# A change to a kernel

A Trainium2 kernel in raw Bass. Each change is traced through the code before it is run; then its result is given, and at the end why.

## The inputs

From the reference program:

~~~python
D_MODEL = 1024
BATCH = 1
SEQ = 256
DEPTH = 2
N_MIXERS = 2
N_A = (DEPTH + 1) // 2
N_B = DEPTH // 2
EPS = 1e-6
A_HEADS = 4
A_DQK = D_MODEL // 8
A_DV = D_MODEL // 4
A_CHUNK = 64
A_TOK = 2 * A_HEADS * A_DQK + 2 * A_HEADS * A_DV + 2 * A_HEADS
B_HEADS = 16
B_KV_HEADS = 2
B_GROUP = B_HEADS // B_KV_HEADS
B_HD = D_MODEL // 16
B_WINDOW = 128
B_BLOCK = 128
B_TOK = (B_HEADS + 2 * B_KV_HEADS) * B_HD
ROT_DIM = B_HD // 4
ROPE_THETA = 500000.0
N_MEM = 256
M_HEADS = 4
M_HD = D_MODEL // 8
M_Q = M_HEADS * M_HD
A_IN = A_TOK + M_Q
B_IN = B_TOK + M_Q
A_OUT = A_HEADS * A_DV + M_Q
B_OUT = B_HEADS * B_HD + M_Q
D_FF = 256 * ((8 * D_MODEL // 3 + 255) // 256)
DEPTH_2 = 1
CHUNK = 64
SSD_EXPAND = 2
SSD_INNER = SSD_EXPAND * D_MODEL
SSD_HEAD_DIM = 64
SSD_HEADS = SSD_INNER // SSD_HEAD_DIM
SSD_GROUPS = 4
SSD_HPG = SSD_HEADS // SSD_GROUPS
SSD_STATE = 128
SSD_CONV = 4
SSD_XBC = SSD_INNER + 2 * SSD_GROUPS * SSD_STATE
SCONV_DIM = D_MODEL
SCONV_K = 3
def setup_inputs(seed=0):
    out = dict(first_inputs(seed))
    for name, value in second_inputs(seed + 1).items():
        if name != "x":
            out[name + "_2"] = value
    return out
def setup_inputs(seed=0):
    import zlib
    import numpy as np
    out = dict(_drawn_inputs(seed))
    spreads = {}
    factors = {'mem_norm_g': 8.0,
     'ffn2_norm_g': 2.892,
     'xa_q_norm_g': 8.0,
     'xa_k_norm_g': 8.0,
     'a_h_norm_g': 3.782,
     'b_q_norm_g': 8.0,
     'b_k_norm_g': 8.0,
     'b_sinks': 200.0,
     'ssd_conv_b_2': 30.692,
     'norm_mix_w_2': 3.495,
     'd_skip_2': 57.0,
     'ssd_norm_w_2': 41.845,
     'norm_ffn_w_2': 5.353}
    for name, (base, spread) in spreads.items():
        noise = np.random.default_rng([zlib.crc32(name.encode()), seed]).standard_normal(out[name].shape)
        drawn = base * np.exp(spread * noise) if base else spread * noise
        out[name] = __import__('jax').numpy.asarray(drawn.astype(out[name].dtype))
    for name, factor in factors.items():
        out[name] = (out[name] * factor).astype(out[name].dtype)
    return out
~~~

## The kernel

This version passes the check below. Parts that the changes do not touch are left out, as marked.

~~~python
from contextlib import ExitStack
import concourse.bass as bass
import numpy as np
from concourse import mybir
F32 = mybir.dt.float32
F32R = mybir.dt.float32r
I32 = mybir.dt.int32
ALU = mybir.AluOpType
ACT = mybir.ActivationFunctionType
AXX = mybir.AxisListType.X
P = 128
T = 256
D = 1024
# ... lines 14 to 16 left out
RING = 3
UNIT = 2048
EPS = 1e-6
# ... lines 20 to 25 left out
SETS = {"lnexp": "natural_log_exp_and_others", "silu": "silu_and_others", "exp": "exp_and_others"}
# ... lines 27 to 34 left out
    def at(self, step):
        return self.known[step] if self.known else 1
def plan_units():
    first, opens = {}, []
    def add(name, pattern):
        first[name] = len(opens)
        opens.extend(c == "g" for c in pattern)
# ... lines 42 to 64 left out
def build(nc, a, out, known=None):
    U, OPENS = plan_units()
    NU = len(OPENS)
    fills = [sum(OPENS[v] for v in range(u + 1) if v % RING == u % RING) for u in range(NU)]
    counts = {e: Count((known or {}).get(e)) for e in ("vec", "act", "pe", "pool", "root")}
    vec, act_, pe_, pool_, root_ = (counts[e] for e in ("vec", "act", "pe", "pool", "root"))
    with ExitStack() as ctx:
        def sb(name, shape, dt=F32):
            return ctx.enter_context(nc.sbuf_tensor(name, shape, dt))
        def sem(name):
            return ctx.enter_context(nc.semaphore(name))
        w_raw = sb("w_raw", [P, RING, UNIT])
        w_hi = sb("w_hi", [P, RING, UNIT], F32R)
        w_lo = sb("w_lo", [P, RING, UNIT], F32R)
# ... lines 79 to 81 left out
        y_hi = sb("y_hi", [P, 16, T], F32R)
        y_lo = sb("y_lo", [P, 16, T], F32R)
        rstd = sb("rstd", [P, T])
        r2 = sb("r2", [P, T])
        norms = sb("norms", [P, 12])
        ssq, rn_v, rn_y, rn_t, rcol = norms[:, 0:4], norms[:, 4:6], norms[:, 6:8], norms[:, 8:10], norms[:, 10:12]
        ident = sb("ident", [P, P])
        ones = sb("ones", [P, P])
        cols = sb("cols", [P, 3, P])
# ... lines 91 to 103 left out
        small = sb("small", [P, 64])
# ... lines 105 to 107 left out
        ps = ctx.enter_context(nc.psum_tensor("ps", [P, 8, 512], F32))
        STAT = 7
# ... lines 110 to 113 left out
        rows = tiles(KB(44, 1.5), P)
        pos = KB(39, 1).bitcast(I32)
        sq_out = tiles(KB(0, 8), D)
        gate_s, h_s = tiles(KB(8, 2)), tiles(KB(10, 2))
        memin = tiles(KB(24, 8), D)
        fin_gain, x_gain, yout = KB(12, 4), tiles(KB(16, 8), D), tiles(KB(24, 8), D)
        w_landed = [sem(f"w_landed{s}") for s in range(RING)]
        w_rounded = sem("w_rounded")
        w_split = sem("w_split")
        w_used = sem("w_used")
# ... lines 124 to 130 stand in the diff
        fin_loaded = sem("fin_loaded")
        x_new = sem("x_new")
        xh_ready, xl_ready = sem("xh_ready"), sem("xl_ready")
        squared, stat_done = sem("squared"), sem("stat_done")
        rs_vec, rs_act = sem("rs_vec"), sem("rs_act")
        ffn_gu, ffn_silu, ffn_h, ffn_ht, ffn_hh, ffn_hl = (sem(n) for n in ("ffn_gu", "ffn_silu", "ffn_h", "ffn_ht", "ffn_hh", "ffn_hl"))
        vec_done, act_done, pe_done, pool_done = (sem(n) for n in ("vec_done", "act_done", "pe_done", "pool_done"))
        def g_src(w, c):
            v = w.rearrange("(k p) c -> p k c", p=P)[:, :, bass.ds(c, 256)]
            return v[:, 0:4], v[:, 4:8]
# ... lines 141 to 143 left out
        FFNS = [(a["ffn1_w_in"][0], a["ffn1_w_in"][0], FF, a["ffn1_w_out"][0]), (a["ffn2_w_in"][0], a["ffn2_w_in"][0], FF, a["ffn2_w_out"][0]),
                (a["ffn1_w_in"][1], a["ffn1_w_in"][1], FF, a["ffn1_w_out"][1]), (a["ffn2_w_in"][1], a["ffn2_w_in"][1], FF, a["ffn2_w_out"][1]),
                (a["w_gate_2"][0], a["w_up_2"][0], 0, a["w_down_2"][0])]
        def gu_src(f, half, i):
            gate, up, at, _ = FFNS[f]
# ... lines 149 to 153 left out
        vec_rows = []
# ... lines 155 to 172 left out
        vector("b_q", a["b_q_norm_g"], 1)
        vector("b_k", a["b_k_norm_g"], 1)
        vector(tuple(f"sconv_w{k}" for k in range(3)), m128(a["sconv_w_2"][0]), 24)
# ... lines 176 to 182 stand in the diff
        PHASES = [("mem", "mem", None), ("ffn0", "ffn0", None), ("mixa", "mix0", 0.5), ("ffn1", "ffn1", 1.0),
                  ("ffn2", "ffn2", 0.5), ("mixb", "mix1", 0.5), ("ffn3", "ffn3", 1.0), ("ssd", "ssd", 0.5),
                  ("ffn4", "ffn4", 0.5),
                  ("final", "final", 1.0)]
        MIXES = [p[0] for p in PHASES if not p[0].startswith("ffn")]
# ... lines 188 to 200 stand in the diff
            return (4 + (U[{"ssd": "dt"}.get(name, name)] + 2) % RING, STAT)[k // 2 % 2]
        def block_of(n, k):
            return ps[:, turn_bank(n, k), (k % 2) * T:(k % 2) * T + T]
        def normed_of(n):
            return (xg_hi, xg_lo) if n else (y_hi, y_lo)
        nth = {int(p[0][3:]): k for k, p in enumerate(q for q in PHASES if q[0].startswith("ffn"))}
# ... lines 207 to 274 left out
        def bank(u):
            return 4 + u % RING
        def wide(ap, n=2):
            return ap.unsqueeze(1).broadcast_to([ap.shape[0], n, ap.shape[1]])
# ... lines 279 to 288 stand in the diff
                    sp.wait_ge(w_split, u - RING + 1 + 6 * i)
                raw = w_raw[:, u % RING, :]
                for j, part in enumerate(src):
                    if split_cols:
# ... lines 293 to 299 stand in the diff
                    for half in range(2):
                        load(v + half, gu_src(f, half, i), n, split_cols=True)
                gate_up(u, 0)
                for i in (1, 2):
                    gate_up(u + 3 * i - 1, i)
                    load(u + 3 * i + 1, down_src(f, i - 1))
                if f == 4:
                    sp.dma_start(fin_gain, a["final_norm_w_2"].partition_broadcast(P)).then_inc(fin_loaded, 16)
                with sp.Fori(0, (NI - 3) // 2) as n:
                    for j in range(2):
                        i, v = 3 + j, u + 8 + 3 * j
                        gate_up(v, 2 * n + i, n)
# ... lines 312 to 318 stand in the diff
                for j in range(2):
                    sp.dma_start(gate_bias[:, j:j + 1], a["a_gate_b"][0][4 * j:4 * j + 4].unsqueeze(1)).then_inc(loaded, 16)
                for dst, src in ((dt_bias, a["dt_bias_2"]), (a_log, a["a_log_2"])):
                    sp.dma_start(dst, src[0].unsqueeze(1)).then_inc(loaded, 16)
                for dst, src in ((sinks[:, :], a["b_sinks"]), (d_all, a["d_skip_2"]), (pos, a["positions"])):
                    sp.dma_start(dst, src[0].partition_broadcast(P)).then_inc(loaded, 16)
# ... lines 325 to 331 stand in the diff
            def mixa():
                for j, c in enumerate([A_GATES] + [256 * k for k in range(12)][:4] + [D + 256 * k for k in range(4)]
                                      + [A_TOK, A_TOK + 256] + [2 * D + 256 * k for k in range(4)]):
                    load(U["mixa"] + j, g_src(a["a_w_in"][0], c))
                for j in range(6):
                    load(U["mixa_out"] + j, d_src(a["a_w_out"][0], 256 * j))
# ... lines 338 to 342 left out
            def ssd():
# ... lines 344 to 364 left out
                for j in range(4):
                    load(U["sproj"] + j, g_src(a["w_sconv_proj_2"][0], 256 * j))
                for j in range(4):
                    load(U["w_o"] + j, d_src(a["w_o_2"][0], 256 * j))
            for name, _, _ in PHASES:
                if name.startswith("ffn"):
# ... lines 371 to 384 stand in the diff
            pool.memset(rows[:, :, :], 0.0).then_inc(pool_done, pool_("rows 0"))
            pool.memset(ones[:, :], 1.0).then_inc(pool_done, pool_("ones"))
            pool.memset(ident[:, :], 0.0).then_inc(pool_done, pool_("ident 0"))
            pool.wait_ge(pool_done, pool_.at("ident 0"))
            pool.affine_select(out=ident[:, :], in_=ident[:, :], compare_op=ALU.not_equal, fill=1.0, base=0,
                               pattern=[[-1, P]], channel_multiplier=1).then_inc(pool_done, pool_("ident"))
            def fill(dst, name, steps):
                pool.memset(dst, 0.0).then_inc(pool_done, pool_(name + " 0"))
                for j, (view, value, base, pattern, compare) in enumerate(steps):
                    pool.wait_ge(pool_done, pool_.at(f"{name} {j}"))
# ... lines 395 to 431 left out
            def ssd():
                def squares(i):
                    pool.wait_ge(act_done, act_.at(f"S zsq {i}"))
                    if i < 4:
                        pool.wait_ge(pool_done, pool_.at(f"S s {(7, 15, 15, 23)[i]}"))
# ... lines 437 to 439 left out
                    pool.tensor_tensor(s_zsq[:, i % 4], z[:, 0], z[:, 1], ALU.add).then_inc(pool_done, pool_(f"S zsq {i}"))
# ... lines 441 to 443 left out
                    for i in {14: (0,), 15: (1,), 18: (2, 3), 21: (4, 5), 22: (6, 7)}.get(c, ()):
                        squares(i)
# ... lines 446 to 461 stand in the diff
                for k in range(4 * half_, 4 * half_ + 4):
                    act.wait_ge(turned, 2 * n + half_ + 1)
# ... lines 464 to 470 stand in the diff
                    act.wait_ge(x_new, 4 * (n - 2) + tt + 3)
                act.activation(sq_out[:, tt], (x if n else memin)[:, tt], ACT.Square, accum_out=ssq[:, tt:tt + 1]).then_inc(squared, 1)
            def norm(n, gain, u):
                round_(u + 1)
                high(n, gain, 0)
                round_(u + 2)
# ... lines 477 to 486 stand in the diff
                act.activation(y, y, ACT.Exp, scale=-0.5).then_inc(rs_act, 1)
            def ffn(f, n, gain):
                u = U[f"ffn{f}"]
                if f:
                    norm(n, gain, u)
# ... lines 492 to 537 left out
                    step(u + 8 + 6 * (bodies - 1), NI - 2, 1)
                    step(u + 11 + 6 * (bodies - 1), NI - 1, 0)
            def mem(n, gain):
# ... lines 541 to 559 stand in the diff
                for j in range(2):
                    evacuated(u + j)
                    q = xq[:, 2 * j:2 * j + 2]
                    act.activation(xsq[:, 2 * j:2 * j + 2], q, ACT.Square).then_inc(act_done, act_(f"{tag} xsq {j}"))
                    act.activation(q, q, ACT.Identity, scale=gain_qk[:, layer:layer + 1]).then_inc(act_done, act_(f"{tag} xq {j}"))
            def mem_exps(tag, p):
                act.wait_ge(vec_done, vec.at(f"{tag} m -max"))
                for h in range(4):
                    for tt in range(2):
                        c = 2 * h + tt
                        act.activation(p[:, c], ps[:, h, tt * T:tt * T + T], ACT.Exp, scale=m_r[:, c:c + 1], bias=m_stat[:, c:c + 1],
                                       accum_out=m_sum[:, c:c + 1]).then_inc(act_done, act_(f"{tag} m exp {c}"))
# ... lines 572 to 580 left out
            def mixa(n, gain):
# ... lines 582 to 625 left out
                def tanh(j):
                    evacuated(u + 11 + j)
                    act.activation(a_o[:, 2 * j:2 * j + 2], a_o[:, 2 * j:2 * j + 2], ACT.Tanh,
                                   scale=0.5).then_inc(act_done, act_(f"A tanh {j}"))
                def high(j):
                    act.wait_ge(vec_done, vec.at(f"A y {j}"))
                    act.activation(y_hi[:, 2 * j:2 * j + 2], a_h[:, 2 * j:2 * j + 2], ACT.Copy).then_inc(act_done, act_(f"A hi {j}"))
# ... lines 633 to 648 left out
            def mixb(n, gain):
# ... lines 650 to 681 left out
                def exps(b):
                    act.wait_ge(vec_done, vec.at(f"B sink {b}"))
                    for h in range(4 * b, 4 * b + 4):
                        for blk, (lo, hi) in enumerate(BLOCKS):
                            s = b_s[:, h % 8, lo:hi]
                            act.activation(s, s, ACT.Exp, scale=b_r[:, blk, h:h + 1], bias=b_stat[:, 1, h, blk:blk + 1],
                                           accum_out=b_stat[:, 2, h, blk:blk + 1]).then_inc(act_done, act_(f"B exp {h} {blk}"))
# ... lines 689 to 713 left out
            def ssd(n, gain):
# ... lines 715 to 729 left out
                def tap(c, at):
                    q = 2 * (c % 2)
                    evacuated(U["bc"] + at)
                    for t in range(2):
                        act.activation(s_cv[:, q + t], s_in[:, q + t], ACT.Identity, scale=col("conv_w3", conv_tile(c) + t),
                                       bias=col("conv_b", conv_tile(c) + t)).then_inc(act_done, act_(f"S tap {c} {t}"))
# ... lines 736 to 744 left out
                def exps(j):
                    use("exp")
                    for h in range(4 * j, 4 * j + 4):
                        if h % 2 == 0:
                            act.wait_ge(vec_done, vec.at(f"S seg {h}"))
                            for i in (h, h + 1):
                                act.activation(s_e[:, i % 6, P:2 * P], half(i % 4 // 2, i)[:, P:], ACT.Exp,
                                               bias=bias_col[:, 64 + i:65 + i]).then_inc(act_done, act_(f"S e {i} 1"))
# ... lines 753 to 794 left out
                for j in range(4):
# ... lines 796 to 802 left out
                    for t in range(2):
                        act.activation(tiles(sc_v[:, q])[:, t], tiles(sc_prod[:, q])[:, t], ACT.Identity,
                                       scale=col("sconv_w2", 2 * j + t)).then_inc(act_done, act_(f"S stap {j} {t}"))
                conv_high(3)
                for j in range(4):
                    round_(U["sproj"] + j + 2)
                    act.wait_ge(vec_done, vec.at(f"S merged {j}"))
                    act.activation(xg_hi[:, 2 * j:2 * j + 2], s_merged[:, 2 * j:2 * j + 2], ACT.Copy).then_inc(act_done, act_(f"S mhi {j}"))
                for j in range(3):
                    round_(U["w_o"] + j + 2)
            def branch_gate(g, name, j):
                evacuated(U[name] + j)
                act.activation(g, g, ACT.Tanh, scale=0.5).then_inc(act_done, act_(f"S {name} {j}"))
            def z_square(i):
                act.wait_ge(vec_done, vec.at(f"S yz {i}"))
                act.activation(s_z[i], s_x[:, 2 * i:2 * i + 2], ACT.Square).then_inc(act_done, act_(f"S zsq {i}"))
            def high_tiles(ks):
# ... lines 820 to 826 stand in the diff
                    ffn(int(name[3:]), n, gain)
# ... lines 828 to 842 stand in the diff
            def split(u, i=0):
                if isinstance(i, int) and u + 6 * i >= NU:
                    return
                s = u % RING
# ... lines 847 to 852 stand in the diff
                    dve.wait_ge(xh_ready, 8 * n + (k | 1) + 1)
                    dve.scalar_tensor_tensor(out=xl[:, k], in0=block_of(n, k), scalar=col(gain, k),
                                             in1=xh[:, k].bitcast(F32), op0=ALU.mult,
                                             op1=ALU.subtract).then_inc(xl_ready, 1)
            def add(n, factor, u, j):
                tt, h = quarters(n)[j]
                xc = x[:, tt, 512 * h:512 * h + 512]
                if j < 3:
                    dve.wait_ge(acc_ready, 3 * (n - 2) + j + 1)
                else:
                    dve.wait_ge(w_used, u)
                dve.scalar_tensor_tensor(out=xc, in0=quarter(tt, h), scalar=factor, in1=xc,
                                         op0=ALU.mult, op1=ALU.add).then_inc(x_new, 1)
            def norm(n, gain, factor, u):
# ... lines 867 to 873 left out
            def root(*args, **kw):
                for _ in root_steps(*args, **kw):
                    pass
            def root_steps(result, stat, v, y, t, scale, eps=EPS, name=None):
# ... lines 878 to 886 left out
                dve.wait_ge(rs_vec, 4 * k + 2)
                dve.scalar_tensor_tensor(out=t, in0=t, scalar=-0.5, in1=v, op0=ALU.mult,
                                         op1=ALU.mult).then_inc(rs_vec, 1)
                yield
                dve.wait_ge(rs_vec, 4 * k + 3)
                dve.scalar_tensor_tensor(out=result, in0=t, scalar=1.5, in1=y, op0=ALU.add,
                                         op1=ALU.mult).then_inc(rs_vec, 1)
                dve.wait_ge(rs_vec, 4 * k + 4)
            def token_root(n):
                dve.wait_ge(squared, 2 * n + 2)
# ... lines 897 to 902 stand in the diff
            def evac(dst, u, i=0, scale=1.0, r=None):
                dve.wait_ge(w_used, u + 1 + 6 * i)
                dve.scalar_tensor_tensor(out=dst, in0=tiles(ps[:, bank(u), :]), scalar=scale, in1=wide(rstd[:, :] if r is None else r),
                                         op0=ALU.mult, op1=ALU.mult).then_inc(drained[u % RING], 1)
            def ffn(f, n, gain, factor):
# ... lines 908 to 951 left out
                if peel:
                    step(u + 8 + 6 * (bodies - 1), NI - 2, 1)
# ... lines 954 to 977 stand in the diff
                r = KB(48, 4)
                dve.wait_ge(vec_done, vec.at("M ksum"))
# ... lines 980 to 990 left out
            def rope_angles():
# ... lines 992 to 997 left out
                for j, shift in ((1, 0.0), (0, 0.25)):
# ... lines 999 to 1008 left out
                    src = ang
                    for k, c in enumerate((c1, c2, c3)):
# ... lines 1011 to 1013 left out
                        src = rope[:, j]
# ... lines 1015 to 1039 left out
            def mixa(n, gain, factor):
# ... lines 1041 to 1061 left out
                one = ones[0:4, 0:1].broadcast_to([4, T])
# ... lines 1063 to 1155 left out
                        dve.tensor_tensor(b_s[:, h % 8], ps[:, BANK["S", h], 0:384], window[:, :], ALU.add).then_inc(vec_done, vec(f"B s {h}"))
# ... lines 1157 to 1426 left out
            def low_a(j):
                dve.wait_ge(act_done, act_.at(f"A hi {j}"))
                dve.tensor_tensor(y_lo[:, 2 * j:2 * j + 2], a_h[:, 2 * j:2 * j + 2], y_hi[:, 2 * j:2 * j + 2].bitcast(F32),
                                  ALU.subtract).then_inc(vec_done, vec(f"A lo {j}"))
# ... lines 1431 to 1437 left out
            dve.memset(pair_rows[:, :], 0.0).then_inc(vec_done, vec("pair_rows 0"))
            dve.wait_ge(vec_done, vec.at("pair_rows 0"))
# ... lines 1440 to 1446 stand in the diff
                    ffn(int(name[3:]), n, gain, factor)
                elif name != "final":
# ... lines 1449 to 1475 stand in the diff
            def block_passes(dst, wsl, w_at, xh, xl, start, stop, inc=None):
                s = wsl
                hi, lo = w_hi[:, s, w_at:w_at + P], w_lo[:, s, w_at:w_at + P]
                pe.matmul(dst, hi, xh, start=start, stop=False, skip_group_check=True)
# ... lines 1480 to 1502 stand in the diff
                    if ready and n == 0:
                        ready(k)
                    last = block_passes(ps[:, b, n * T:n * T + T], s, k * 256 + off, xh[:, kt0 + k],
                                        xl[:, kt0 + k], opens and n == 0 and k == 0, k == 7)
                last.then_inc(w_used, 1)
            def gate_up(u, half_, it=0, norm=None, first=None):
                s = u % RING
                pe.wait_ge(w_split, u + 1 + 6 * it)
                for tt in range(2):
                    if first is not None:
                        pe.wait_ge(ffn_h, first + tt)
                    for k in range(4):
# ... lines 1515 to 1517 left out
                        tok = slice(tt * P, tt * P + P)
# ... lines 1519 to 1521 left out
                    if norm is not None and norm > 1 and half_ == 0 and tt == 0:
                        turn(norm, 2)
                        turn(norm, 3)
                last.then_inc(w_used, 1)
            def d_unit(u, it=0, Y=None, y0=0, start=False, norm=None, hidden=None):
                s = u % RING
                yh, yl = Y or (y_hi, y_lo)
# ... lines 1529 to 1534 stand in the diff
                    if norm is not None and j < 3:
                        last.then_inc(acc_ready, 1)
                    if norm is not None and norm < len(PHASES) - 1 and j in (1, 2):
                        turn(norm, j - 1)
                    if hidden and j == 1:
                        hidden()
                last.then_inc(w_used, 1)
            def turn(n, j):
                tt, h = QUARTERS[j]
                if n > 1:
                    pe.wait_ge(x_new, 4 * (n - 2) + j + 1)
                for k in range(4 * h, 4 * h + 4):
                    last = pe.transpose(block_of(n, k)[:, tt * P:tt * P + P], (x if n else memin)[:, tt, k * P:k * P + P], ident[:, :])
                if tt:
                    last.then_inc(turned, 1)
            def token_row(n):
                pe.wait_ge(rs_vec, root_.at(f"norm {n}") + 3)
                for tt in range(2):
                    last = pe.matmul(ps[:, STAT, tt * P:tt * P + P], rcol[:, tt:tt + 1].broadcast_to([P, P]), ident[:, :], start=True, stop=True)
                last.then_inc(stat_done, 1)
            def ffn(f, n):
# ... lines 1556 to 1583 left out
                        gate_up(u + 8 + 3 * j, 0, b)
                        gate_up(u + 9 + 3 * j, 1, b)
                        down(u + 10 + 3 * j, 2 * b + 2 + j, j, b, hidden=lambda: hidden(2 * b + 3 + j))
# ... lines 1587 to 1604 stand in the diff
                    last = pe.matmul(ps[:, h // 2, (h % 2) * T:(h % 2) * T + T], ones[:, :], tiles(KB(40, 4))[:, h],
                                     start=True, stop=True)
                last.then_inc(pe_done, pe_("M ksum"))
                g_unit(u + 3, X=(y_hi, y_lo))
# ... lines 1609 to 1832 left out
            def ssd(n):
# ... lines 1834 to 1898 left out
                for j in range(4):
                    k = U["aproj"] + 2 * j
                    pe.wait_ge(vec_done, vec.at("S lo 7"))
                    g_unit(k, X=(y_hi, y_lo))
                    pe.wait_ge(vec_done, vec.at("S lo 15"))
                    g_unit(k + 1, X=(y_hi, y_lo), kt0=8, into=k, opens=False)
                for j in range(12):
                    g_unit(U["sconv"] + j)
                for j in range(4):
                    g_unit(U["sproj"] + j, X=(y_hi, y_lo), ready=lambda k: pe.wait_ge(vec_done, vec.at(f"S slo {k // 2}")))
                for j in range(4):
# ... lines 1910 to 1921 stand in the diff
                    ffn(int(name[3:]), n)
                elif name != "final":
                    {"mem": mem, "mixa": mixa, "mixb": mixb, "ssd": ssd}[name](n)
# ... lines 1925 to 1930 left out
def kernel(**inputs):
# ... lines 1932 to 1940 left out
    _, marks = program(None)
    nc, _ = program(marks)
    return run_bass_kernel_spmd(nc, [arrays], core_ids=[0]).results[0]["out_0_dram"]
~~~

## The check

Each version is built for the chip and then run in the instruction-level simulator with its race detector on. The run must end, and the outputs must be finite and agree with the reference within bounds. A version can fail by a data race, a semaphore race, a deadlock, NaN or inf, wrong values, a read of memory that it has not written, or a refusal by the build. The simulator fills memory that was never written with NaN and refuses most reads of bytes that still belong to an earlier tile.

## Change 1, to the kernel above

~~~diff
--- before.py
+++ after.py
@@ -124,7 +124,9 @@
         drained = [sem(f"drained{b}") for b in range(RING)]
         loaded = sem("loaded")
         gain_loaded = sem("gain_loaded")
-        x_loaded, mem_loaded = sem("x_loaded"), sem("mem_loaded")
+        x_loaded, mem_loaded = sem("x_loaded"), [sem(f"mem_loaded{h}") for h in range(2)]
+        half_landed = [sem(f"half_landed{u}") for u in range(2)]
+        half_rounded, half_split = sem("half_rounded"), sem("half_split")
         stored = sem("stored")
         acc_ready = sem("acc_ready")
         turned = sem("turned")
@@ -176,7 +178,8 @@
         vector(tuple(f"conv_w{k}" for k in range(4)), m128(a["ssd_conv_w_2"][0]), 96, 1)
         vector("conv_b", r128(a["ssd_conv_b_2"][0]), 24, 1)
         vector("ssd_norm", r128(a["ssd_norm_w_2"][0]), 16, 2)
-        N_SMALL = sum(P // v[1].shape[1] for v in vec_rows[1:]) + 8
+        N_SMALL = sum(P // v[1].shape[1] for v in vec_rows[2:]) + 8
+        N_EARLY = 24
         def col(name, k=0):
             tile, at = GAIN[name]
             return cols[:, tile, at + k:at + k + 1]
@@ -188,13 +191,15 @@
         LAST = ([p[0] for p in PHASES if p[0].startswith("ffn")] or [""])[-1]
         norm_of = {p[0]: (n, p[1], p[2]) for n, p in enumerate(PHASES)}
         QUARTERS = ((0, 0), (1, 0), (0, 1), (1, 1))
+        FINAL = ((0, 0, 512), (0, 512, 512), (1, 0, 512), (1, 512, 256), (1, 768, 256))
+        fin_sum, fin_b, fin_v, fin_y, fin_t = (small[:, 8 * k:8 * k + 8] for k in range(5))
         def quarters(n):
             return QUARTERS if n < len(PHASES) - 1 else ((0, 0), (0, 1), (1, 0), (1, 1))
         def quarter(tt, half):
             return ps[:, 2 * half + tt, :]
         def turn_bank(n, k):
             name = PHASES[n][0]
-            if n == 1:
+            if n < 2:
                 return k // 2
             if name.startswith("ffn"):
                 return 6 + k // 2 % 2
@@ -279,10 +284,15 @@
         block = ctx.enter_context(nc.Block())
         @block.sync
         def _(sp):
-            sp.dma_start(memin, a["mem"][0].rearrange("(k p) d -> p k d", p=P)).then_inc(mem_loaded, 16)
+            def mem_half(h):
+                sp.dma_start(memin[:, :, 512 * h:512 * h + 512], a["mem"][0].rearrange("(k p) d -> p k d", p=P)[:, :, 512 * h:512 * h + 512]).then_inc(mem_loaded[h], 16)
+            mem_half(0)
             sp.wait_ge(pool_done, pool_.at("rows 0"))
-            sp.dma_start(rows[0:8, 0, :], vec_rows[0][1]).then_inc(gain_loaded, 16)
-            def load(u, src, i=0, split_cols=False):
+            for at, ap, n, _ in vec_rows[0:2]:
+                sp.dma_start(rows[at:at + n, 0, :], ap).then_inc(gain_loaded, 16)
+            def landing(u, j):
+                return half_landed[u] if u < 2 and j == 0 else w_landed[u % RING]
+            def load(u, src, i=0, split_cols=False, between=None):
                 if isinstance(i, int) and u + 6 * i >= NU:
                     return
                 if u >= RING:
@@ -293,7 +303,9 @@
                         dst = raw.rearrange("p (k c) -> p k c", k=4)[:, :, 256 * j:256 * j + 256]
                     else:
                         dst = raw[:, 1024 * j:1024 * j + 1024].rearrange("p (k c) -> p k c", k=part.shape[1])
-                    sp.dma_start(dst, part).then_inc(w_landed[u % RING], 16)
+                    sp.dma_start(dst, part).then_inc(landing(u, j), 16)
+                    if j == 0 and between:
+                        between()
             def ffn(f):
                 u = U[f"ffn{f}"]
                 def gate_up(v, i, n=0):
@@ -312,7 +324,7 @@
                         load(v + 2, down_src(f, 2 * n + i - 1), n)
                 load(u + 3 * NI - 1, down_src(f, NI - 1))
             def small_inputs():
-                for at, ap, n, tile in vec_rows[1:]:
+                for at, ap, n, tile in vec_rows[2:]:
                     w = ap.shape[1]
                     for c in range(0, P, w):
                         sp.dma_start(rows[at:at + n, tile, c:c + w], ap).then_inc(loaded, 16)
@@ -325,7 +337,7 @@
                 sp.dma_start(inv_freq[:, :], a["inv_freq"]).then_inc(loaded, 16)
             def mem():
                 for j in range(3):
-                    load(U["mem"] + j, g_src(a["mem_w_kv"], 256 * j))
+                    load(U["mem"] + j, g_src(a["mem_w_kv"], 256 * j), between=None if j else lambda: mem_half(1))
                 sp.dma_start(x[:, :, :], a["x"][0].rearrange("(k p) d -> p k d", p=P)).then_inc(x_loaded, 16)
                 small_inputs()
                 load(U["mem"] + 3, g_src(a["mem_w_kv"], 768))
@@ -371,14 +383,15 @@
                     ffn(int(name[3:]))
                 elif name != "final":
                     {"mem": mem, "mixa": mixa, "mixb": mixb, "ssd": ssd}[name]()
-            for tt in range(2):
-                for h in range(2):
-                    if h:
-                        sp.wait_ge(vec_done, vec.at(f"out {tt}"))
-                    else:
-                        sp.wait_ge(act_done, act_.at(f"out {tt}"))
-                    f = slice(512 * h, 512 * h + 512)
-                    sp.dma_start(out[0][tt * P:tt * P + P, f], yout[:, tt, f]).then_inc(stored, 16)
+            def store(tt, h):
+                f = slice(512 * h, 512 * h + 512)
+                sp.dma_start(out[0][tt * P:tt * P + P, f], yout[:, tt, f]).then_inc(stored, 16)
+            sp.wait_ge(vec_done, vec.at("out 0 1"))
+            store(0, 1)
+            sp.wait_ge(pool_done, pool_.at("out 0 0"))
+            store(0, 0)
+            sp.wait_ge(vec_done, vec.at("out 1 1"))
+            store(1, 1)
             sp.wait_ge(stored, 64)
         @block.gpsimd
         def _(pool):
@@ -446,16 +459,28 @@
             for name, _, _ in PHASES[:-1]:
                 if name in ("mixa", "mixb", "ssd"):
                     {"mixa": mixa, "mixb": mixb, "ssd": ssd}[name]()
+            n = norm_of["final"][0]
+            for tt in range(2):
+                pool.wait_ge(vec_done, vec.at("F gain"))
+                pool.wait_ge(x_new, 4 * (n - 2) + 2 * tt + 1)
+                pool.tensor_tensor(x_gain[:, tt, 0:512], x[:, tt, 0:512], fin_gain[:, 0:512], ALU.mult).then_inc(pool_done, pool_(f"x gain {tt}"))
+            pool.wait_ge(vec_done, vec.at("F r 0"))
+            pool.wait_ge(pool_done, pool_.at("x gain 0"))
+            pool.tensor_tensor(yout[:, 0, 0:512], x_gain[:, 0, 0:512], rcol[:, 0:1].broadcast_to([P, 512]), ALU.mult).then_inc(pool_done, pool_("out 0 0"))
         @block.scalar
         def _(act):
             roots = [0]
             def round_(u, i=0):
                 if isinstance(i, int) and u + 6 * i >= NU:
                     return
-                act.wait_ge(w_landed[u % RING], 32 * (u // RING + 1) + 64 * i)
+                act.wait_ge(w_landed[u % RING], 32 * (u // RING + 1) - (16 if u % RING < 2 else 0) + 64 * i)
                 if u >= RING:
                     act.wait_ge(w_used, u - RING + 1 + 6 * i)
                 act.activation(w_hi[:, u % RING, :], w_raw[:, u % RING, :], ACT.Copy).then_inc(w_rounded, 1)
+            def round_half(u, j):
+                act.wait_ge(w_landed[u] if j else half_landed[u], 16)
+                c = slice(1024 * j, 1024 * j + 1024)
+                act.activation(w_hi[:, u, c], w_raw[:, u, c], ACT.Copy).then_inc(w_rounded if j else half_rounded, 1)
             def evacuated(u, i=0):
                 act.wait_ge(drained[u % RING], fills[u] + 2 * i)
             def high(n, gain, half_):
@@ -464,7 +489,8 @@
                     act.activation(normed_of(n)[0][:, k], block_of(n, k), ACT.Identity, scale=col(gain, k)).then_inc(xh_ready, 1)
             def square(n, tt):
                 if n == 0:
-                    act.wait_ge(mem_loaded, 16)
+                    for h in range(2):
+                        act.wait_ge(mem_loaded[h], 16)
                 elif n == 1:
                     act.wait_ge(x_loaded, 16)
                 else:
@@ -477,10 +503,11 @@
                 square(n, 0)
                 high(n, gain, 1)
                 square(n, 1)
-            def root(y, v):
+            def root(y, v, load=True):
                 k = roots[0]
                 roots[0] += 1
-                act.preload_act_table_set(SETS["lnexp"])
+                if load:
+                    act.preload_act_table_set(SETS["lnexp"])
                 act.wait_ge(rs_vec, 4 * k + 1)
                 act.activation(y, v, ACT.Ln).then_inc(rs_act, 1)
                 act.wait_ge(rs_act, 2 * k + 1)
@@ -541,19 +568,21 @@
                 u = U["mem"]
                 act.wait_ge(vec_done, vec.at("mem gain"))
                 high(n, gain, 0)
-                round_(u + 1)
+                round_half(u, 1)
                 high(n, gain, 1)
+                for j in range(2):
+                    round_half(u + 1, j)
                 for tt in range(2):
                     square(n, tt)
+                root(rn_y, rn_v, load=False)
                 round_(u + 2)
-                root(rn_y, rn_v)
-                round_(u + 3)
-                for half_ in range(2):
-                    high(n + 1, PHASES[1][1], half_)
                 for j in range(2):
                     evacuated(u + j)
                     act.activation(tiles(KB(40 + 2 * j, 2)), mem_k[:, 2 * j:2 * j + 2],
                                    ACT.Square).then_inc(act_done, act_(f"M sq {j}"))
+                round_(u + 3)
+                for half_ in range(2):
+                    high(n + 1, PHASES[1][1], half_)
                 round_(u + 4)
                 round_(u + 5)
             def query_squares(tag, u, xq, xsq, layer):
@@ -820,7 +849,8 @@
                 for k in ks:
                     act.wait_ge(vec_done, vec.at(f"S yn {k}"))
                     act.activation(y_hi[:, k], s_x[:, k], ACT.Copy).then_inc(act_done, act_(f"S hi {k}"))
-            round_(0)
+            act.preload_act_table_set(SETS["lnexp"])
+            round_half(0, 0)
             for name, gain, _ in PHASES:
                 n = norm_of[name][0]
                 if name.startswith("ffn"):
@@ -828,15 +858,28 @@
                 elif name != "final":
                     {"mem": mem, "mixa": mixa, "mixb": mixb, "ssd": ssd}[name](n, gain)
             n = norm_of["final"][0]
-            for tt in range(2):
-                for h in range(2):
-                    j = 2 * tt + h
-                    act.wait_ge(x_new, 4 * (n - 2) + j + 1)
-                    act.activation(sq_out[:, tt, 512 * h:512 * h + 512], x[:, tt, 512 * h:512 * h + 512], ACT.Square, accum_out=ssq[:, j:j + 1]).then_inc(squared, 1)
-                root(rn_y[:, tt:tt + 1], rn_v[:, tt:tt + 1])
-                act.wait_ge(rs_vec, 4 * roots[0])
-                act.wait_ge(vec_done, vec.at(f"x gain {tt}"))
-                act.activation(yout[:, tt, 0:512], x_gain[:, tt, 0:512], ACT.Identity, scale=rcol[:, tt:tt + 1]).then_inc(act_done, act_(f"out {tt}"))
+            act.preload_act_table_set(SETS["lnexp"])
+            def sum_square(k):
+                tt, c, w = FINAL[k]
+                act.wait_ge(x_new, 4 * (n - 2) + k + 1)
+                act.activation(sq_out[:, tt, c:c + w], x[:, tt, c:c + w], ACT.Square, accum_out=fin_sum[:, k:k + 1]).then_inc(act_done, act_(f"F sq {k}"))
+            def seed(tt, k):
+                act.wait_ge(vec_done, vec.at(f"F b {tt}"))
+                act.wait_ge(act_done, act_.at(f"F sq {k}"))
+                act.activation(fin_y[:, tt:tt + 1], fin_sum[:, k:k + 1], ACT.Ln, scale=1.0 / D, bias=fin_b[:, tt:tt + 1]).then_inc(act_done, act_(f"F ln {tt}"))
+                act.wait_ge(act_done, act_.at(f"F ln {tt}"))
+                act.activation(fin_y[:, tt:tt + 1], fin_y[:, tt:tt + 1], ACT.Exp, scale=-0.5).then_inc(act_done, act_(f"F y {tt}"))
+            sum_square(0)
+            sum_square(1)
+            seed(0, 1)
+            for k in (2, 3, 4):
+                sum_square(k)
+            seed(1, 4)
+            act.wait_ge(vec_done, vec.at("F r 1"))
+            act.wait_ge(pool_done, pool_.at("x gain 1"))
+            act.activation(yout[:, 1, 0:512], x_gain[:, 1, 0:512], ACT.Identity, scale=rcol[:, 1:2]).then_inc(act_done, act_("out 1 0"))
+            act.wait_ge(act_done, act_.at("out 1 0"))
+            act.dma_start(out[0][P:, 0:512], yout[:, 1, 0:512]).then_inc(stored, 16)
         @block.vector
         def _(dve):
             roots = [0]
@@ -847,6 +890,11 @@
                 dve.wait_ge(w_rounded, u + 1 + 6 * i)
                 dve.tensor_tensor(w_lo[:, s, :], w_raw[:, s, :], w_hi[:, s, :].bitcast(F32),
                                   ALU.subtract).then_inc(w_split, 1)
+            def split_half(u, j):
+                dve.wait_ge(w_rounded if j else half_rounded, u + 1)
+                c = slice(1024 * j, 1024 * j + 1024)
+                dve.tensor_tensor(w_lo[:, u, c], w_raw[:, u, c], w_hi[:, u, c].bitcast(F32),
+                                  ALU.subtract).then_inc(w_split if j else half_split, 1)
             def low(n, gain, half_):
                 xh, xl = normed_of(n)
                 for k in range(4 * half_, 4 * half_ + 4):
@@ -897,6 +945,8 @@
                 root(rcol, ssq[:, 0:2], rn_v, rn_y, rn_t, 1.0 / D, name=f"norm {n}")
             def token_row(n):
                 token_root(n)
+                row_copy(n)
+            def row_copy(n):
                 dve.wait_ge(stat_done, MIXES.index(PHASES[n][0]) + 1)
                 dve.tensor_copy(rstd[:, :], ps[:, STAT, 0:T]).then_inc(vec_done, vec(f"rstd {n}"))
                 dve.wait_ge(vec_done, vec.at(f"rstd {n}"))
@@ -954,24 +1004,27 @@
                     step(u + 11 + 6 * (bodies - 1), NI - 1, 0)
             def mem(n, gain, factor):
                 u = U["mem"]
-                split(u)
+                split_half(u, 0)
                 low(n, gain, 0)
-                split(u + 1)
+                split_half(u, 1)
                 low(n, gain, 1)
+                for j in range(2):
+                    split_half(u + 1, j)
+                token_root(n)
                 split(u + 2)
-                dve.wait_ge(pe_done, pe_.at("vectors"))
-                dve.tensor_copy(cols[:, 0, 8:], ps[:, 3, 8:P]).then_inc(vec_done, vec("cols 0"))
-                dve.tensor_copy(cols[:, 1:, :], ps[:, 3, P:3 * P].rearrange("p (a b) -> p a b", a=2)).then_inc(vec_done, vec("cols"))
-                token_row(n)
+                row_copy(n)
                 evac(mem_k[:, 0:2], u)
                 evac(mem_k[:, 2:4], u + 1)
                 split(u + 3)
                 for half_ in range(2):
                     low(n + 1, PHASES[1][1], half_)
                 evac(tiles(KB(32, 2)), u + 2)
-                split(u + 4)
+                dve.wait_ge(pe_done, pe_.at("vectors"))
+                dve.tensor_copy(cols[:, 0, N_EARLY:], ps[:, STAT, N_EARLY:P]).then_inc(vec_done, vec("cols 0"))
+                dve.tensor_copy(cols[:, 1:, :], ps[:, STAT, P:3 * P].rearrange("p (a b) -> p a b", a=2)).then_inc(vec_done, vec("cols"))
                 dve.wait_ge(pe_done, pe_.at("M ksum"))
                 dve.tensor_copy(KB(44, 4), ps[:, 0:2, :].rearrange("p a b -> p (a b)")).then_inc(vec_done, vec("M ksum"))
+                split(u + 4)
                 evac(tiles(KB(34, 2)), u + 3)
                 split(u + 5)
             def mem_keys():
@@ -1440,7 +1493,7 @@
             for j in range(2):
                 dve.memset(pair_rows[64 * j:64 * j + 64, 16 + j:17 + j], 1.0).then_inc(vec_done, vec(f"pair_rows {j + 1}"))
             dve.wait_ge(pe_done, pe_.at("mem gain"))
-            dve.tensor_copy(cols[:, 0, 0:8], ps[:, STAT, 0:8]).then_inc(vec_done, vec("mem gain"))
+            dve.tensor_copy(cols[:, 0, 0:N_EARLY], ps[:, STAT, 0:N_EARLY]).then_inc(vec_done, vec("mem gain"))
             for name, gain, factor in PHASES:
                 n = norm_of[name][0]
                 if name.startswith("ffn"):
@@ -1449,27 +1502,57 @@
                     {"mem": mem, "mixa": mixa, "mixb": mixb, "ssd": ssd}[name](n, gain, factor)
             n, gain, factor = norm_of["final"]
             dve.wait_ge(fin_loaded, 16)
-            def final_root(tt):
-                c = slice(tt, tt + 1)
-                dve.wait_ge(squared, 2 * n + 2 * tt + 2)
-                dve.tensor_tensor(ssq[:, c], ssq[:, 2 * tt:2 * tt + 1], ssq[:, 2 * tt + 1:2 * tt + 2], ALU.add).then_inc(vec_done, vec(f"ssq {tt}"))
-                dve.wait_ge(vec_done, vec.at(f"ssq {tt}"))
-                root(rcol[:, c], ssq[:, c], rn_v[:, c], rn_y[:, c], rn_t[:, c], 1.0 / D)
-            def gained(tt):
-                dve.wait_ge(x_new, 4 * (n - 2) + 2 * tt + 1)
-                dve.tensor_tensor(x_gain[:, tt, 0:512], x[:, tt, 0:512], fin_gain[:, 0:512], ALU.mult).then_inc(vec_done, vec(f"x gain {tt}"))
+            dve.tensor_scalar(fin_gain, fin_gain, -0.5, None, ALU.mult).then_inc(vec_done, vec("F gain"))
+            def final_add(k):
+                tt, c, w = FINAL[k]
+                if k < 4:
+                    dve.wait_ge(acc_ready, 3 * (n - 2) + k + 1)
+                else:
+                    dve.wait_ge(vec_done, vec.at("F partial"))
+                    dve.wait_ge(w_used, NU)
+                xc = x[:, tt, c:c + w]
+                dve.scalar_tensor_tensor(out=xc, in0=quarter(tt, c // 512)[:, 0:w] if k < 4 else ps[:, STAT, 0:256], scalar=factor, in1=xc,
+                                         op0=ALU.mult, op1=ALU.add).then_inc(x_new, 1)
+            def one(ap, tt):
+                return ap[:, tt:tt + 1]
+            def refine(tt):
+                dve.wait_ge(act_done, act_.at(f"F y {tt}"))
+                dve.wait_ge(vec_done, vec.at(f"F v {tt}"))
+                dve.tensor_scalar(one(fin_t, tt), one(fin_y, tt), one(fin_y, tt), one(fin_v, tt), ALU.mult, ALU.mult).then_inc(vec_done, vec(f"F t {tt}"))
+                dve.wait_ge(vec_done, vec.at(f"F t {tt}"))
+                dve.scalar_tensor_tensor(out=one(rcol, tt), in0=one(fin_t, tt), scalar=-3.0, in1=one(fin_y, tt), op0=ALU.add,
+                                         op1=ALU.mult).then_inc(vec_done, vec(f"F r {tt}"))
+                dve.wait_ge(vec_done, vec.at(f"F r {tt}"))
+            def last_sum(tt, k):
+                dve.wait_ge(act_done, act_.at(f"F sq {k}"))
+                dve.wait_ge(vec_done, vec.at(f"F b {tt}"))
+                dve.scalar_tensor_tensor(out=one(fin_v, tt), in0=one(fin_sum, k), scalar=1.0 / D, in1=one(fin_b, tt), op0=ALU.mult,
+                                         op1=ALU.add).then_inc(vec_done, vec(f"F v {tt}"))
             def output(tt):
                 dve.scalar_tensor_tensor(out=yout[:, tt, 512:], in0=x[:, tt, 512:], scalar=rcol[:, tt:tt + 1], in1=fin_gain[:, 512:],
-                                         op0=ALU.mult, op1=ALU.mult).then_inc(vec_done, vec(f"out {tt}"))
-            add(n, factor, NU, 0)
-            add(n, factor, NU, 1)
-            gained(0)
-            final_root(0)
-            add(n, factor, NU, 2)
-            add(n, factor, NU, 3)
-            gained(1)
+                                         op0=ALU.mult, op1=ALU.mult).then_inc(vec_done, vec(f"out {tt} 1"))
+            dve.wait_ge(w_used, NU - 1)
+            xc = x[:, 1, 768:]
+            dve.scalar_tensor_tensor(out=xc, in0=quarter(1, 1)[:, 256:], scalar=factor, in1=xc, op0=ALU.mult,
+                                     op1=ALU.add).then_inc(vec_done, vec("F partial"))
+            final_add(0)
+            final_add(1)
+            dve.wait_ge(act_done, act_.at("F sq 0"))
+            dve.tensor_scalar(one(fin_b, 0), one(fin_sum, 0), 1.0 / D, EPS, ALU.mult, ALU.add).then_inc(vec_done, vec("F b 0"))
+            last_sum(0, 1)
+            final_add(2)
+            refine(0)
+            final_add(3)
+            final_add(4)
+            dve.wait_ge(act_done, act_.at("F sq 2"))
+            dve.tensor_scalar(one(fin_t, 2), one(fin_sum, 2), 1.0 / D, EPS, ALU.mult, ALU.add).then_inc(vec_done, vec("F part"))
+            dve.wait_ge(act_done, act_.at("F sq 3"))
+            dve.wait_ge(vec_done, vec.at("F part"))
+            dve.scalar_tensor_tensor(out=one(fin_b, 1), in0=one(fin_sum, 3), scalar=1.0 / D, in1=one(fin_t, 2), op0=ALU.mult,
+                                     op1=ALU.add).then_inc(vec_done, vec("F b 1"))
             output(0)
-            final_root(1)
+            last_sum(1, 4)
+            refine(1)
             output(1)
         @block.tensor
         def _(pe):
@@ -1480,23 +1563,28 @@
                 pe.matmul(dst, hi, xl, start=False, stop=False, skip_group_check=True)
                 last = pe.matmul(dst, lo, xh, start=False, stop=stop, skip_group_check=True)
                 return last
-            def row_passes(dst, xh, xl, s, at, start, stop):
-                hi, lo = w_hi[:, s, at:at + 512], w_lo[:, s, at:at + 512]
+            def row_passes(dst, xh, xl, s, at, start, stop, width=512):
+                hi, lo = w_hi[:, s, at:at + width], w_lo[:, s, at:at + width]
                 pe.matmul(dst, xh, hi, start=start, stop=False, skip_group_check=True)
                 pe.matmul(dst, xh, lo, start=False, stop=False, skip_group_check=True)
                 return pe.matmul(dst, xl, hi, start=False, stop=stop, skip_group_check=True)
-            def g_unit(u, i=0, X=None, kt0=0, offs=(0, P), into=None, norm=None, opens=True, ready=None):
+            def g_unit(u, i=0, X=None, kt0=0, offs=(0, P), into=None, norm=None, opens=True, ready=None, halves=False):
                 s, b = u % RING, 4 + (u if into is None else into) % RING
                 xh, xl = X or (xg_hi, xg_lo)
-                pe.wait_ge(w_split, u + 1 + 6 * i)
+                if halves:
+                    pe.wait_ge(half_split, u + 1)
+                else:
+                    pe.wait_ge(w_split, u + 1 + 6 * i)
                 if opens and fills[u] > 1:
                     pe.wait_ge(drained[s], fills[u] - 1 + 2 * i)
                 order = [(n, off, k) for n, off in enumerate(offs) for k in range(8)]
-                if norm is not None:
+                if norm is not None or halves:
                     order = [(n, off, k) for h in range(2) for n, off in enumerate(offs) for k in range(4 * h, 4 * h + 4)]
                 for n, off, k in order:
+                    if halves and (n, k) == (0, 4):
+                        pe.wait_ge(w_split, u + 1)
                     if norm is not None and n == 0:
-                        if k == 4:
+                        if norm and k == 4:
                             turn(norm, 2)
                             turn(norm, 3)
                         pe.wait_ge(xl_ready, 8 * norm + k + 1)
@@ -1529,6 +1617,15 @@
                 pe.wait_ge(w_split, u + 1 + 6 * it)
                 for j, (tt, h) in enumerate(quarters(norm or 0)):
                     tok = slice(tt * P, tt * P + P)
+                    if j == 3 and norm == len(PHASES) - 1:
+                        pe.wait_ge(vec_done, vec.at("F partial"))
+                        for c, dst in ((0, quarter(tt, h)[:, 0:256]), (256, ps[:, STAT, 0:256])):
+                            for k in range(2):
+                                last = row_passes(dst, yh[:, y0 + k, tok], yl[:, y0 + k, tok], s, k * D + 512 * h + c,
+                                                  c == 256 and k == 0, k == 1, width=256)
+                            if c == 0:
+                                last.then_inc(acc_ready, 1)
+                        continue
                     for k in range(2):
                         last = row_passes(quarter(tt, h), yh[:, y0 + k, tok], yl[:, y0 + k, tok], s, k * D + 512 * h,
                                           start and k == 0, k == 1)
@@ -1587,18 +1684,18 @@
                 down(u + 3 * NI - 1, NI - 1, 0, norm=n + 1)
             def mem(n):
                 u = U["mem"]
-                g_unit(u, X=(y_hi, y_lo), norm=n)
-                pe.wait_ge(loaded, 16 * N_SMALL)
-                for tile in range(3):
-                    last = pe.transpose(ps[:, 3, tile * P:tile * P + P], rows[:, tile, :], ident[:, :])
-                last.then_inc(pe_done, pe_("vectors"))
-                g_unit(u + 1, X=(y_hi, y_lo))
+                g_unit(u, X=(y_hi, y_lo), norm=n, halves=True)
+                g_unit(u + 1, X=(y_hi, y_lo), halves=True)
                 token_row(n)
                 pe.wait_ge(x_loaded, 16)
-                pe.wait_ge(vec_done, vec.at("cols"))
                 for j in range(4):
                     turn(n + 1, j)
                 g_unit(u + 2, X=(y_hi, y_lo))
+                pe.wait_ge(loaded, 16 * N_SMALL)
+                pe.wait_ge(vec_done, vec.at(f"rstd {n}"))
+                for tile in range(3):
+                    last = pe.transpose(ps[:, STAT, tile * P:tile * P + P], rows[:, tile, :], ident[:, :])
+                last.then_inc(pe_done, pe_("vectors"))
                 pe.wait_ge(xl_ready, 8 * n + 16)
                 for h in range(4):
                     pe.wait_ge(act_done, act_.at(f"M sq {h // 2}"))
@@ -1910,12 +2007,13 @@
                     pe.wait_ge(vec_done, vec.at(f"S mlo {j}"))
                     d_unit(U["w_o"] + j, Y=(xg_hi, xg_lo), y0=2 * j, start=j == 0, norm=n + 1 if j == 3 else None)
             pe.wait_ge(pool_done, pool_.at("ident"))
-            pe.wait_ge(gain_loaded, 16)
-            pe.transpose(ps[:, STAT, 0:8], rows[0:8, 0, :], ident[0:8, 0:8]).then_inc(pe_done, pe_("mem gain"))
-            pe.wait_ge(mem_loaded, 16)
-            pe.wait_ge(vec_done, vec.at("mem gain"))
-            for j in range(2):
-                turn(0, j)
+            for h in range(2):
+                pe.wait_ge(mem_loaded[h], 16)
+                turn(0, 2 * h)
+                turn(0, 2 * h + 1)
+                if h == 0:
+                    pe.wait_ge(gain_loaded, 32)
+                    pe.transpose(ps[:, STAT, 0:N_EARLY], rows[0:N_EARLY, 0, :], ident[0:N_EARLY, 0:N_EARLY]).then_inc(pe_done, pe_("mem gain"))
             for name, _, _ in PHASES:
                 n = norm_of[name][0]
                 if name.startswith("ffn"):
~~~

### Trace

1. Hunks in order.
- Semaphores: `mem_loaded` becomes a pair; `half_landed[0..1]`, `half_rounded` and `half_split` are new.
- `N_SMALL` counts `vec_rows[2:]`; `N_EARLY = 24`.
- `FINAL` splits the last quarter; `fin_*` take columns 0 to 39 of `small`. `turn_bank` gives banks 0..3 for n = 0 too.
- SP: mem in halves, two early gain rows, per-half landing, new stores.
- Pool: `x gain`, `out 0 0`.
- ACT: `round_half`, new order in `mem`, new final tail with one DMA.
- DVE: `split_half`, `row_copy`, `cols` from STAT, new final tail.
- PE: `halves`, the split last quarter (bank 3 and STAT), "vectors" in STAT, new prologue.

2. Weight landing counts. For u = 0, part 0 adds 16 to `half_landed[0]` and part 1 adds 16 to `w_landed[0]`. `round_half(0,1)` waits for 16. Unit 3 adds 32, and `round_(3)` waits for 32*2-16 = 48, which is the total. Slot 1 is the same; slot 2 has no subtraction, so `round_(2)` waits for 32. Could unit 3 add early to a count someone still waits on? Its load waits `w_split` >= 1, which follows `round_half(0,1)`. That closes it.

3. Split counts. `half_rounded` reaches 1 and 2, and `w_rounded` 1 and 2, for units 0 and 1; `split_half` waits u+1 on each. PE waits `half_split` u+1, then at (n,k) = (0,4) `w_split` u+1. Order runs k 0..3 for both offsets, which lie in columns 0..1023, then k 4..7. The second half is therefore not read early. `start` is set only at n = 0, k = 0, so the bank's bits are cleared once and offset 1 overwrites clear bits.

4. Mem transposes. `turn(0,0)`, `turn(0,1)` read columns 0..511 after `mem_loaded[0]` and write banks 0 and 1; `turned` = 1. `turn(0,2)`, `turn(0,3)` follow `mem_loaded[1]`, write banks 2 and 3; `turned` = 2. ACT `high(0, half)` waits 1 and 2. `if norm and k == 4` stops a second turn for norm 0. SP issues half 1 from `between` in load 0, with no wait on PE, so PE is not stuck.

5. `turn(1,j)` reuses banks 0..3. Do readers of norm 0 remain? `g_unit(u, norm=0)` waited `xl_ready` up to 8, and each low waits its `xh_ready`. Both readers are finished. The removed wait on `cols` guarded bank 3, which "vectors" no longer uses.

6. Bank 7. The early transpose writes 0..23 and DVE copies them. ACT waits "mem gain" before `high`, and PE's `xl_ready` waits come after that, so `token_row` is ordered. "vectors" waits `rstd 0`, set after DVE's STAT read. Can ffn0 write bank 7 before the `cols` copies end? Mem owns units 0..3; ffn0's first unit is 4 and `gate_up` waits `w_split` >= 5. `split(u + 4)` now stands after both `cols` copies and the ksum copy, so that count closes it.

7. Early rows. `gain_loaded` totals 32 and PE waits 32. `vec_rows[1]` itself is left out; that it fills rows 8..23 of tile 0 at full width cannot be read. `loaded`: the eight others are 2+2+3+1 = 8, matching `+ 8`. Rows are at KB 44..45.5; `M sq` writes 40..44, so the later read of rows does not overlap it. The DVE write to KB(44,4) waits "M ksum", issued after "vectors". The address of `mem_k` is left out.

8. Cycles in mem. ACT: halves, squares, root, `round_(2)`, M sq 0 and 1, `round_(3)`, high(1). DVE: halves, root, split 2, `row_copy`, evac 0 and 1, split 3, low(1), evac 2, cols, ksum, split 4. M sq needs evac 0 and 1, which precede split 3. PE runs units 0 and 1, token_row, turns, unit 2 (`w_split` 3), vectors, then ksum after `xl_ready` 16 and M sq. Every producer comes ahead of its consumer; there is no cycle. The root without a load stays in lnexp, preloaded at the start.

9. Final accumulation, n = 9. Earlier phases gave `acc_ready` 7*3 = 21 and `x_new` 28. PE adds for j = 0,1,2 and for c = 0, giving 22..25, as `final_add(0..3)` wait. "F partial" waits `w_used` NU-1, then reads bank 3 columns 256.. while PE may write banks 0, 2, 1. PE waits "F partial" before touching bank 3. The c = 0 passes have start False and accumulate; the c = 256 passes open STAT with start True. `final_add(4)` waits `w_used` NU and adds only the last unit's share, so columns 768.. receive each term once. While DVE reads bank 3, PE writes bank 7. Bank 7's former readers fed the hidden values that the last down unit consumes.

10. Final arithmetic. b0 = s0/D + EPS; v0 = s1/D + b0; the seed uses the same sum. t = y*y*v and r = (t-3)*y, which is -2 times the Newton value; `fin_gain` carries -0.5. The product is right. Token tile 1 uses s2, s3 and s4 over 512+256+256 columns. Each EPS is added once.

11. Order in the tail. ACT `seed(0,1)` waits F b 0, which needs only F sq 0. `refine(0)` waits F y 0. `seed(1,4)` waits F b 1, needing F sq 2 and 3, issued earlier by ACT. No cycle arises. Is DVE's own read of x in `output` covered? `refine` waits F y, which follows ACT's `x_new` 30 or 33. The read of `fin_gain` is covered by the later count "F partial".

12. Pool reads x[0] after 29 and x[1] after 31, the adds of those exact halves. Its operands are all SBUF. `rcol` broadcast waits "F r 0". The Trainium skill (DVE scalar operands) requires two pointer scalars to share a dtype; `fin_y` and `fin_v` are both fp32. ACT's DMA waits "out 1 0"; SP's three stores plus this one give `stored` 64.

13. Other uses of `small` are left out; `fin_sum` is written by `accum_out` before its reads, and the mixers are over by then.

14. Weighing: no printed line shows a fault. The riskiest access is the use of STAT for "vectors" ahead of ffn0, closed by `split(u + 4)` after the copies; next is bank 3's partial read, closed by `pe.wait_ge(vec_done, vec.at("F partial"))`. The remaining doubt lies in unseen addresses and `vec_rows[1]`. The forecast is that the version passes.

Verdict before the run: it passes the check (chance of passing: 85 in 100).

### Result

The version passed the check. It also gave the right result on a Trainium2 chip.

## Why change 1 passed

A near version failed with a data race:

~~~text
PsumBankConflict: PSUM bank conflict (core 0): DVE READ(ps) and the earlier PE WRITE(ps) both use PSUM bank 3, partitions 0-31, and nothing orders them: the earlier instruction is PE instruction #8982 and engine DVE is only synchronized with PE instructions through #8976.
Prior Instruction I-12704 :  PE Matmult out=[dt.float32@ps_set+1792:[[4096, 128], [1, 256]]] in=[dt.float32r@w_hi_set+3840:[[6144, 128], [1, 256]], dt.float32r@y_lo_set+384:[[4096, 128], [1, 128]]] start_tensor_calc=False stop_tensor_calc=True tile_size=(128, 128) tile_position=(0, 0)  update:S[w_used]++1
[cut]
~~~

From that version to this one:

~~~diff
--- before.py
+++ after.py
@@ -1509,7 +1509,8 @@
                     dve.wait_ge(acc_ready, 3 * (n - 2) + k + 1)
                 else:
+                    dve.wait_ge(vec_done, vec.at("F partial"))
                     dve.wait_ge(w_used, NU)
                 xc = x[:, tt, c:c + w]
-                dve.scalar_tensor_tensor(out=xc, in0=quarter(tt, c // 512)[:, c % 512:c % 512 + w], scalar=factor, in1=xc,
+                dve.scalar_tensor_tensor(out=xc, in0=quarter(tt, c // 512)[:, 0:w] if k < 4 else ps[:, STAT, 0:256], scalar=factor, in1=xc,
                                          op0=ALU.mult, op1=ALU.add).then_inc(x_new, 1)
             def one(ap, tt):
@@ -1531,4 +1532,8 @@
                 dve.scalar_tensor_tensor(out=yout[:, tt, 512:], in0=x[:, tt, 512:], scalar=rcol[:, tt:tt + 1], in1=fin_gain[:, 512:],
                                          op0=ALU.mult, op1=ALU.mult).then_inc(vec_done, vec(f"out {tt} 1"))
+            dve.wait_ge(w_used, NU - 1)
+            xc = x[:, 1, 768:]
+            dve.scalar_tensor_tensor(out=xc, in0=quarter(1, 1)[:, 256:], scalar=factor, in1=xc, op0=ALU.mult,
+                                     op1=ALU.add).then_inc(vec_done, vec("F partial"))
             final_add(0)
             final_add(1)
@@ -1614,8 +1619,9 @@
                     tok = slice(tt * P, tt * P + P)
                     if j == 3 and norm == len(PHASES) - 1:
-                        for c in (0, 256):
+                        pe.wait_ge(vec_done, vec.at("F partial"))
+                        for c, dst in ((0, quarter(tt, h)[:, 0:256]), (256, ps[:, STAT, 0:256])):
                             for k in range(2):
-                                last = row_passes(quarter(tt, h)[:, c:c + 256], yh[:, y0 + k, tok], yl[:, y0 + k, tok], s, k * D + 512 * h + c,
-                                                  start and k == 0, k == 1, width=256)
+                                last = row_passes(dst, yh[:, y0 + k, tok], yl[:, y0 + k, tok], s, k * D + 512 * h + c,
+                                                  c == 256 and k == 0, k == 1, width=256)
                             if c == 0:
                                 last.then_inc(acc_ready, 1)
~~~

The easiest place to break is the last down unit's final quarter, `quarter(1, 1)`, which is bank 3. The near version wrote both 256-column pieces there. The first piece's last matmul raised `acc_ready`, so DVE could read columns 0..255 while PE was still writing columns 256..511.

The message fits. `ps_set+1792` is 3*512+256. #8982 is six matmuls after #8976, which is one piece (two k, three passes each), and its update is `w_used`. DVE was ordered only through #8976. The deciding rule is in the message and in the Trainium skill (PSUM): two engines on one bank and quadrant collide even at disjoint columns.

Now `(256, ps[:, STAT, 0:256])` sends the second piece to bank 7, so DVE's read of bank 3 after `acc_ready` 25 meets no PE write there. The older sum in bank 3, columns 256 and up, is added early, after `dve.wait_ge(w_used, NU - 1)`. PE's `pe.wait_ge(vec_done, vec.at("F partial"))` holds the last unit's bank 3 writes until that read ends. The STAT piece opens with `c == 256 and k == 0`, so it holds only the last unit's share. `final_add(4)` reads it after `w_used` reaches NU, and each term enters x once.

The trace in hindsight. The forecast was right. Step 9 decided it: "While DVE reads bank 3, PE writes bank 7", together with the "F partial" waits, is exactly the difference from the near version. Recounted: `acc_ready` 22..25, `x_new` 29..33 and `stored` 64 all hold. Step 14 put the "vectors" use of STAT first and bank 3 second; the near run shows bank 3 was the place that broke. Step 7's `vec_rows[1]` and the address of `mem_k`, step 6's unit numbers, and step 9's former readers of bank 7 rested on left-out lines. The pass shows no fault from them in the simulator, and the chip's result was right as well.

To carry over. When an accumulation's last quarter is split so that a reader can start after the first piece, check whether the second piece is still being written to the same PSUM bank, since disjoint columns do not separate two engines. If it moves to another bank, check that the older partial sum is added once and that its read is ordered against PE's writes to its bank.
